# A change to a kernel

A Trainium2 kernel in Tile. Each change is traced through the code before it is run; then its result is given, and at the end why.

## The inputs

From the reference program:

~~~python
D_MODEL = 1024
BATCH = 1
SEQ = 512
DEPTH = 1
MOBA_HEADS = 8
MOBA_HEAD_DIM = 64
MOBA_WIDTH = MOBA_HEADS * MOBA_HEAD_DIM
MOBA_BLOCK = 256
MOBA_TOPK = 3
MOBA_QCHUNK = 128
HGRN_HEADS = 4
HGRN_KDIM = 128
HGRN_VDIM = 128
HGRN_WIDTH = HGRN_HEADS * HGRN_VDIM
HGRN_CHUNK = 64
LOG_DECAY_MASK = -1e4
EXP_CLIP = 30.0
REL_BUCKETS = 32
REL_MAX_DIST = 2048
PLE_DIM = 256
RMS_EPS = 1e-6
NEG_INF = -1e30
IN_COLS = (MOBA_WIDTH,) * 4 + (HGRN_HEADS * HGRN_KDIM,) * 2 + (HGRN_WIDTH,) * 2 + (D_MODEL,) * 2
IN_WIDTH = sum(IN_COLS)
kernel_name = 'hybrid_moba_hgrn2_gated_merge'
_drawn_inputs = setup_inputs
def setup_inputs(seed: int = 0) -> dict:
    key = jax.random.key(seed)
    ks = jax.random.split(key, 14)
    f32 = jnp.float32
    nrm = lambda k, shp: jax.random.normal(k, shp, f32)
    return {
        'x': nrm(ks[0], (BATCH, SEQ, D_MODEL)),
        'p': nrm(ks[1], (DEPTH, BATCH, SEQ, PLE_DIM)),
        'norm_gain': 1.0 + 0.05 * nrm(ks[2], (DEPTH, D_MODEL)),
        'w_in': nrm(ks[3], (DEPTH, D_MODEL, IN_WIDTH)) * D_MODEL ** -0.5,
        'q_norm_gain': 1.0 + 0.05 * nrm(ks[4], (DEPTH, MOBA_HEAD_DIM)),
        'k_norm_gain': 1.0 + 0.05 * nrm(ks[5], (DEPTH, MOBA_HEAD_DIM)),
        'rel_bias': 0.5 * nrm(ks[6], (REL_BUCKETS, MOBA_HEADS)),
        'hgrn_lb_logits': 0.1 * nrm(ks[7], (DEPTH, HGRN_HEADS * HGRN_KDIM)),
        'hgrn_out_gain': 1.0 + 0.05 * nrm(ks[8], (DEPTH, HGRN_WIDTH)),
        'w_up_a': nrm(ks[9], (DEPTH, MOBA_WIDTH, D_MODEL)) * MOBA_WIDTH ** -0.5,
        'w_up_b': nrm(ks[10], (DEPTH, HGRN_WIDTH, D_MODEL)) * HGRN_WIDTH ** -0.5,
        'w_out': nrm(ks[11], (DEPTH, D_MODEL, D_MODEL)) * D_MODEL ** -0.5,
        'w_ple': nrm(ks[12], (DEPTH, PLE_DIM, D_MODEL)) * PLE_DIM ** -0.5,
        'w_ple_gate': nrm(ks[13], (DEPTH, D_MODEL, D_MODEL)) * D_MODEL ** -0.5,
    }
def setup_inputs(seed=0):
    import zlib
    import numpy as np
    out = dict(_drawn_inputs(seed))
    spreads = {}
    factors = {'q_norm_gain': 8.0, 'k_norm_gain': 8.0, 'rel_bias': 3.077, 'hgrn_out_gain': 4.29}
    for name, (base, spread) in spreads.items():
        noise = np.random.default_rng([zlib.crc32(name.encode()), seed]).standard_normal(out[name].shape)
        drawn = base * np.exp(spread * noise) if base else spread * noise
        out[name] = jnp.asarray(drawn.astype(out[name].dtype))
    for name, factor in factors.items():
        out[name] = (out[name] * factor).astype(out[name].dtype)
    return out
~~~

## The kernel

This version passes the check below.

~~~python
import math
from contextlib import ExitStack
import numpy as np
import concourse.bass as bass
import concourse.tile as tile
from concourse import mybir
from concourse._compat import with_exitstack
from concourse.masks import make_identity
F32 = mybir.dt.float32
R = mybir.dt.float32r
I32 = mybir.dt.int32
AF = mybir.ActivationFunctionType
OP = mybir.AluOpType
AX = mybir.AxisListType
S = 512
D = 1024
KD = D // 128
NT = S // 128
HEADS = 8
HPAIRS = 4
GH = 4
PLE = 256
EPS = 1e-6
NEG = -1e30
LEVELS = (16, 8, 4, 2, 1)
STEPS = ((0, 1, 2), (3,))
PACE = (20.0, 21.0)
HP = 2.5
H0 = 8.0
HOP = 9.0
BESIDE = 30.0
LD = 2
LATE = 3
EARLY = (2, 3, 4, 5)
WARM = 9
XN = (0.6,) * 7 + (2.0, 0.6)
ORDER = [("bg", 0), ("ag", 0), ("bf", 1), ("bg", 1), ("ag", 1), ("gb", 0), ("bf", 2), ("gb", 1), ("gb", 2), ("bg", 2), ("ag", 2),
         ("gb", 3), ("bf", 3), ("gb", 4), ("gb", 5), ("bg", 3), ("ag", 3), ("ga", 0), ("ga", 1), ("gb", 6), ("gb", 7),
         ("ga", 4), ("ga", 2), ("ga", 3), ("ga", 5), ("ga", 6), ("ga", 7)] + [("ub", i) for i in range(KD)]
AHEAD = 150
FAR = 10
ENG = {mybir.EngineType.PE}
FIRST = {mybir.EngineType.Activation, mybir.EngineType.DVE, mybir.EngineType.SP}
NSMALL = 18
@with_exitstack
def hybrid_layer_kernel(
    ctx: ExitStack,
    tc: tile.TileContext,
    xT: bass.AP,
    xhead: bass.AP,
    pT: bass.AP,
    smalls: bass.AP,
    ed: bass.AP,
    masks: bass.AP,
    w_tok: bass.AP,
    w_tr: bass.AP,
    w_up: bass.AP,
    w_o: bass.AP,
    w_g: bass.AP,
    w_p: bass.AP,
    out: bass.AP,
):
    nc = tc.nc
    V, A, G, PE = nc.vector, nc.scalar, nc.gpsimd, nc.tensor
    cst = ctx.enter_context(tc.tile_pool(name="cst", bufs=1))
    sb = ctx.enter_context(tc.tile_pool(name="sb", bufs=1))
    psum = ctx.enter_context(tc.tile_pool(name="psum", bufs=1, space=bass.MemoryType.PSUM))
    ctx.enter_context(tc.manual_schedule(engines=ENG))
    scratch = ctx.enter_context(tc.tile_pool(name="scratch", bufs=2, space=bass.MemoryType.DRAM))
    BUFS = {"w": 2, "wh": 3, "wl": 3, "A": 16, "X": 16, "YB": 8, "H": 12, "T": 3, "Q": 4, "KT": 2, "SG": 4, "VV": 4, "s32": 1, "st": 1, "N": 1, "ps": 8}
    def unit(tag, name, dt=F32, shape=(128, 512)):
        return sb.tile(list(shape), dt, tag=tag, bufs=BUFS[tag], name=name)
    def bank(tag, name):
        return psum.tile([128, 512], F32, tag=tag, bufs={"mm": 3, "g": 2, "a": 3}[tag], name=name)
    now = [0.0]
    sides = []
    done = set()
    def spawn(gen, after=0.0):
        sides.append([now[0] + after, gen])
    def run_due():
        again = True
        while again:
            again = False
            for s_ in list(sides):
                w = s_[0]
                if callable(w):
                    if not w():
                        continue
                elif w > now[0]:
                    continue
                again = True
                try:
                    y = next(s_[1])
                    s_[0] = y if callable(y) else now[0] + y
                except StopIteration:
                    sides.remove(s_)
    def tick(us):
        now[0] += us
        run_due()
    def cost(us):
        now[0] += us
    def in_order(inst):
        tc.stamp_issue_order_token(inst.ins, "side")
    dense = []
    def held(inst):
        tc.add_manual_dep(inst.ins, dense[-1].ins.name,
                          mybir.DependencyInfo(mybir.DependencyClass.NoSync, mybir.DependencyReason.SCHED_ONLY))
        return inst
    def drain(name):
        while name not in done:
            tick(0.5)
    sm = cst.tile([128, NSMALL], F32, name="sm")
    mkf = cst.tile([128, 32 + 32 * len(LEVELS)], F32, name="mkf")
    xr = []
    def load_x(k0, k1):
        for k in range(k0, k1):
            t = unit("H", f"xr{k}")
            nc.sync.dma_start(t, xT[k])
            xr.append(t)
    pb = cst.tile([128, 9, 512], F32, name="pb")
    xfirst = pb[:, 0, 0:272]
    raw0 = unit("w", "wf0", shape=(128, 2, 512))
    A.preload_act_table_set("natural_log_exp_and_others")
    with tc.high_priority():
        nc.scalar.dma_start(sm, smalls)
    warm = bank("g", "warm")
    one = nc.const_aps.tensor(1.0, (128, 128), F32)
    for i in range(WARM):
        PE.matmul(warm[:, 0:128], one, one, start=True, stop=True)
    epsc = cst.tile([128, 1], F32, name="epsc")
    V.memset(epsc, EPS)
    onec = cst.tile([128, 1], F32, name="onec")
    V.memset(onec, 1.0)
    ident = cst.tile([128, 128], F32, name="ident")
    make_identity(nc, ident)
    sc = cst.tile([128, NT, 128], F32, name="sc")
    G.memset(sc, 0.0)
    gain = sm[:, 0:8]
    kgain = sm[:, 9:10]
    ogain = sm[:, 10:14]
    lbl = sm[:, 14:18]
    eye = mkf[:, 0:32]
    mk = mkf[:, 32:].bitcast(I32).rearrange("p (l t) -> p l t", l=len(LEVELS))
    qgain = cst.tile([128, 1], F32, name="qgain")
    lb = cst.tile([128, 6, GH], F32, name="lb")
    lbv, ln1mlb = lb[:, 3], lb[:, 5]
    def lower_bound():
        V.tensor_scalar(qgain, sm[:, 8:9], 0.125, None, op0=OP.mult)
        V.tensor_copy(lb[:, 0], lbl)
        V.tensor_sub(lb[:, 1], lbl, lb[:, 0])
        A.activation(lb[:, 1], lb[:, 1], AF.Exp)
        V.reciprocal(lb[:, 2], lb[:, 1])
        V.tensor_mul(lb[:, 2], lb[:, 1], lb[:, 2])
        V.tensor_sub(lb[:, 3], lb[:, 2], lb[:, 2])
        V.tensor_scalar(lb[:, 4], lb[:, 3], -1.0, 1.0, op0=OP.mult, op1=OP.add)
        A.activation(lb[:, 5], lb[:, 4], AF.Ln)
    def split(hi, lo, src):
        A.activation(hi, src, AF.Copy)
        V.tensor_tensor(lo, src, hi.bitcast(F32), op=OP.subtract)
    def scale_split(hi, lo, src, g):
        A.activation(hi, src, AF.Copy, scale=g)
        V.scalar_tensor_tensor(lo, src, g, hi.bitcast(F32), op0=OP.mult, op1=OP.subtract)
    wseq, wraw, wtile, wpos = [], [], [], [0]
    late = []
    def w_sequence():
        wseq.extend((w_tok[g, kp], 2, 512) for g, kp in ((2, 0), (3, 0), (2, 1), (2, 2), (2, 3), (3, 1), (3, 2), (3, 3)))
        wseq.extend([(w_tr[0], KD, 128), (w_tr[4], KD, 128)])
        wseq.extend((w_tok[g, kp], 2, 512) for g in (0, 1) for kp in range(4))
        for kind, i in ORDER:
            if kind == "bf":
                wseq.extend([(w_tr[i], KD, 128), (w_tr[4 + i], KD, 128)])
            elif kind == "ub":
                wseq.append((w_up[i, 1], 4, 128))
            else:
                wseq.append((w_tr[{"bg": 12, "ag": 8, "ga": 16, "gb": 24}[kind] + i], KD, 128))
        for n in range(KD):
            wseq.append((w_up[n, 0], 4, 128))
        late.append(len(wseq))
        for n in range(KD):
            wseq.append((w_o[n], KD, 128))
        for n in range(KD):
            wseq.append((w_g[n], KD, 128))
    w_sequence()
    def w_load(upto):
        while len(wraw) <= min(upto, len(wseq) - 1):
            ap, kn, cols = wseq[len(wraw)]
            if len(wraw) >= late[0] or len(wraw) in EARLY:
                raw = unit("VV", f"wf{len(wraw)}", shape=(128, 2, 512)).rearrange("p a b -> p (a b)").rearrange(
                    "p (k c) -> p k c", k=kn)
            else:
                raw = unit("w", f"wf{len(wraw)}", shape=(128, kn, cols))
            (G if len(wraw) >= FAR else nc.sync).dma_start(raw, ap)
            wraw.append(raw)
    def w_split(upto):
        while len(wtile) <= min(upto, len(wseq) - 1):
            i = len(wtile)
            w_load(i)
            ap, kn, cols = wseq[i]
            hi = unit("wh", f"wh{i}", R, (128, kn, cols))
            lo = unit("wl", f"wl{i}", R, (128, kn, cols))
            split(hi, lo, wraw[i])
            wtile.append((hi, lo))
    def weight(ap, ahead=LD):
        i = wpos[0]
        wpos[0] += 1
        assert wseq[i][0] is ap or str(wseq[i][0]) == str(ap), i
        w_load(i + ahead + (LATE if i + ahead + LATE >= late[0] else 0))
        w_split(i + ahead)
        return wtile[i]
    def mm3(ps, wh, wl, xh, xl, kn, us=0.227):
        n, tot = 0, 3 * kn
        for k in range(kn):
            for a, b in ((wh, xh), (wh, xl), (wl, xh)):
                dense.append(PE.matmul(ps, a[:, k, :], b[k], start=(n == 0), stop=(n == tot - 1)))
                n += 1
            tick(3 * us)
    def sigmoid(dst, src):
        A.activation(dst, src, AF.Exp, scale=-1.0)
        A.activation(dst, dst, AF.Ln, bias=onec[:, 0:1])
        A.activation(dst, dst, AF.Exp, scale=-1.0)
    def rsqrt(y, t, ms):
        A.activation(t, ms, AF.Ln, bias=epsc[:ms.shape[0], 0:1])
        A.activation(y, t, AF.Exp, scale=-0.5)
        V.scalar_tensor_tensor(t, ms, EPS, y, op0=OP.add, op1=OP.mult)
        V.tensor_tensor(t, t, y, op=OP.mult)
        V.tensor_scalar(t, t, -0.5, 1.5, op0=OP.mult, op1=OP.add)
        V.tensor_tensor(y, y, t, op=OP.mult)
    def token_sums(sq, tmp, scale):
        V.transpose(tmp, sq)
        part = sb.tile([128, 16], F32, tag="n16", bufs=2, name="npart")
        V.tensor_reduce(part, tmp.rearrange("p (j c) -> p j c", c=32), axis=AX.X, op=OP.add)
        quad = sb.tile([32, 16, 4], F32, tag="n64", bufs=2, name="nquad")
        for i in range(4):
            A.activation(quad[:, :, i], part[32 * i:32 * i + 32], AF.Copy, scale=scale)
        ms = sb.tile([32, 16], F32, tag="n16", bufs=2, name="nms")
        V.tensor_reduce(ms, quad, axis=AX.X, op=OP.add)
        return ms
    def token_factor(ms):
        y = sb.tile([32, 16], F32, tag="n16b", bufs=2, name="ny")
        t = sb.tile([32, 16], F32, tag="n16b", bufs=2, name="nt")
        rsqrt(y, t, ms)
        return y
    def token_spread(dst, y):
        wide = sb.tile([128, 16], F32, tag="n16", bufs=2, name="nwide")
        for i in range(4):
            A.activation(wide[32 * i:32 * i + 32], y, AF.Copy)
        V.transpose(dst, wide[:, :, None].to_broadcast([128, 16, 32]))
    wraw.append(raw0)
    with tc.high_priority():
        nc.sync.dma_start(xfirst, xhead)
        for i in range(2):
            nc.sync.dma_start(raw0[:, 0, 256 * i:256 * i + 256], wseq[0][0][:, 0, 256 * i:256 * i + 256])
        x0 = unit("H", "xr0")
        xr.append(x0)
        nc.sync.dma_start(x0[:, 256:512], xT[0][:, 256:512])
        raw1 = unit("w", "wf1", shape=(128, 2, 512))
        wraw.append(raw1)
        nc.sync.dma_start(raw1[:, 0], wseq[1][0][:, 0])
        load_x(1, 2)
        nc.sync.dma_start(raw0[:, 1], wseq[0][0][:, 1])
        nc.sync.dma_start(raw1[:, 1], wseq[1][0][:, 1])
        load_x(2, 3)
    gh, gl, xh, xl = [], [], [], []
    rt = cst.tile([128, NT], F32, name="rt")
    def x_gain(k0, k1):
        for k in range(k0, k1):
            h_ = unit("A", f"gh{k}", R)
            l_ = unit("A", f"gl{k}", R)
            scale_split(h_, l_, xr[k], gain[:, k:k + 1])
            gh.append(h_)
            gl.append(l_)
    def w_halves(i):
        hi = unit("wh", f"wh{i}", R, (128, 2, 512))
        lo = unit("wl", f"wl{i}", R, (128, 2, 512))
        wtile.append((hi, lo))
        for kk in range(2):
            if i == 0 and kk == 0:
                c0, c1 = slice(0, 256), slice(256, 512)
                V.tensor_copy(hi[:, 0, c0], raw0[:, 0, c0])
                yield
                A.activation(hi[:, 0, c1], raw0[:, 0, c1], AF.Copy)
                for c in (c0, c1):
                    V.tensor_tensor(lo[:, 0, c], raw0[:, 0, c], hi[:, 0, c].bitcast(F32), op=OP.subtract)
                yield
                continue
            A.activation(hi[:, kk], wraw[i][:, kk], AF.Copy)
            V.tensor_tensor(lo[:, kk], wraw[i][:, kk], hi[:, kk].bitcast(F32), op=OP.subtract)
            yield
    ssum = unit("H", "ssum")
    rstd = unit("H", "rstd")
    def x_square(k):
        if k == 0:
            A.activation(ssum, xr[0], AF.Square)
            return
        t = unit("H", f"xsq{k}")
        A.activation(t, xr[k], AF.Square)
        V.tensor_tensor(ssum, ssum, t, op=OP.add)
    def x_normalise(rstd):
        def scaled(k):
            if k < KD:
                V.scalar_tensor_tensor(xr[k], xr[k], gain[:, k:k + 1], rstd, op0=OP.mult, op1=OP.mult)
        scaled(0)
        scaled(1)
        yield XN[0]
        for k in range(KD):
            h_ = unit("X", f"xh{k}", R)
            l_ = unit("X", f"xl{k}", R)
            split(h_, l_, xr[k])
            xh.append(h_)
            xl.append(l_)
            scaled(k + 2)
            yield XN[k + 1]
        done.add("x")
    def proj_tr(i, name):
        ws = weight(w_tr[i])
        ps = bank("mm", name)
        mm3(ps, ws[0], ws[1], xh, xl, KD)
        return ps
    def prod_tok(banks, xh, xl, w, k, kk, t):
        wh, wl = w
        s_ = slice(t * 128, t * 128 + 128)
        for i, (a, b) in enumerate(((xh[k], wh), (xl[k], wh), (xh[k], wl))):
            dense.append(PE.matmul(banks[t], a[:, s_], b[:, kk, :], start=(k == 0 and i == 0), stop=(k == KD - 1 and i == 2)))
        tick(0.681)
    def tok_pair(banks, xh, xl, ws, kp, one_by_one=False):
        w2 = [weight(w) for w in ws]
        if one_by_one:
            order = [(k2, kk, t) for k2 in range(2) for t in range(NT) for kk in range(2)]
        else:
            order = [(k2, kk, t) for h2 in (0, 2) for t in (h2, h2 + 1) for k2 in range(2) for kk in range(2)]
        for k2, kk, t in order:
            prod_tok(banks, xh, xl, w2[k2], 2 * (kp + k2) + kk, kk, t)
    def proj_tok(g, name, xh, xl):
        banks = [bank("mm" if t else "a", f"{name}{t}") for t in range(NT)]
        for kp in (0, 2):
            tok_pair(banks, xh, xl, [w_tok[g, kp], w_tok[g, kp + 1]], kp, kp == 0 and name == "ak")
        return banks
    def proj_values(xh, xl):
        bi = [bank("mm" if t < 3 else "a", f"bi{t}") for t in range(NT)]
        av = [bank("a" if t < 2 else "g", f"av{t}") for t in range(NT)]
        start(0)
        wb, wa = weight(w_tok[2, 0], 0), weight(w_tok[3, 0], 0)
        wh, wl = wb
        c0, c1 = slice(0, 256), slice(256, 512)
        for a, b, c in ((xh, wh, c0), (xl, wh, c0), (xh, wh, c1), (xl, wh, c1), (xh, wl, c0), (xh, wl, c1)):
            for t in range(2):
                PE.matmul(bi[t][:, c], a[0][:, t * 128:t * 128 + 128], b[:, 0, c],
                          start=(a is xh and b is wh and c == c0), stop=False)
        tick(1.44)
        for t in (2, 3):
            prod_tok(bi, xh, xl, wb, 0, 0, t)
        for banks, w, k in ((av, wa, 0), (bi, wb, 1), (av, wa, 1)):
            for t in range(NT):
                prod_tok(banks, xh, xl, w, k, k, t)
        for kp in range(1, 4):
            start(kp)
            w = weight(w_tok[2, kp], 0)
            for kk, t in [(kk, t) for t in range(NT) for kk in range(2)] if kp == 3 else \
                    [(kk, t) for kk in range(2) for t in range(NT)]:
                prod_tok(bi, xh, xl, w, 2 * kp + kk, kk, t)
        return bi, av
    def proj_av(av, xh, xl):
        w = weight(w_tok[3, 1])
        for kk in range(2):
            for t in range(NT):
                prod_tok(av, xh, xl, w, 2 + kk, kk, t)
        tok_pair(av, xh, xl, [w_tok[3, 2], w_tok[3, 3]], 2)
    def values(banks, name, scale=None):
        v = []
        for t in range(NT):
            if t % 2 == 0:
                pair = unit("VV", f"{name}v{t}", shape=(128, 2, 512))
            v.append(pair[:, t % 2])
            A.activation(v[t], banks[t], AF.Copy, scale=1.0 if scale is None else scale[:, t:t + 1])
        return v
    def silu_block(i, name):
        ps = proj_tr(i, name)
        t = unit("SG", name + "s")
        sigmoid(t, ps)
        V.tensor_tensor(t, t, ps, op=OP.mult)
        done.add(name)
        return t
    hg = {}
    runs = [1000]
    def beside_attention():
        seen, until = runs[0], now[0] + BESIDE
        if seen < 1000:
            yield lambda: runs[0] > seen or now[0] >= until
    def hgrn_gates(h, F, Q):
        a = unit("H", f"ha{h}")
        A.activation(a, F, AF.Abs)
        A.activation(a, a, AF.Exp, scale=-1.0)
        A.activation(a, a, AF.Ln, bias=onec[:, 0:1])
        um = unit("H", f"hu{h}")
        in_order(V.tensor_scalar(um, F, -1.0, 30.0, op0=OP.mult, op1=OP.min))
        A.activation(um, um, AF.Exp)
        A.activation(um, um, AF.Ln, bias=onec[:, 0:1], scale=lbv[:, h:h + 1])
        V.scalar_tensor_tensor(a, F, 0.0, a, op0=OP.min, op1=OP.subtract)
        kb = unit("H", f"hk{h}")
        V.tensor_tensor(kb, a, F, op=OP.subtract)
        A.activation(kb, kb, AF.Exp, bias=ln1mlb[:, h:h + 1])
        V.tensor_tensor(a, a, um, op=OP.add)
        cum = um
        for c in range(NT):
            s_ = slice(c * 128, c * 128 + 128)
            V.tensor_tensor_scan(cum[:, s_], onec.to_broadcast([128, 128]), a[:, s_], 0.0, OP.mult, OP.add)
        q = a
        sigmoid(q, Q)
        V.tensor_tensor(q, q, Q, op=OP.mult)
        hg[h] = (kb, q, cum)
    def hgrn_intra(h):
        kb, q, cum = hg[h]
        def kq(b):
            x = unit("Q", f"hx{h}_{b}")
            n = S // (2 * b)
            def v(t, half):
                return t.rearrange("p (n two b) -> p n two b", two=2, b=b)[:, :, half, :]
            ref = v(cum, 0)[:, :, b - 1:b].to_broadcast([128, n, b])
            if b > 1:
                in_order(V.tensor_tensor(v(x, 0), ref, v(cum, 0), op=OP.subtract))
                V.tensor_tensor(v(x, 1), v(cum, 1), ref, op=OP.subtract)
                A.activation(x, x, AF.Exp)
                V.tensor_tensor(v(x, 0), v(kb, 0), v(x, 0), op=OP.mult)
            else:
                in_order(V.tensor_tensor(v(x, 1), v(cum, 1), v(cum, 0), op=OP.subtract))
                A.activation(v(x, 1), v(x, 1), AF.Exp)
                A.activation(v(x, 0), v(kb, 0), AF.Copy)
            V.tensor_tensor(v(x, 1), v(q, 1), v(x, 1), op=OP.mult)
            return x
        def queries(t, b):
            return t.rearrange("p (n two b) -> p n two b", two=2, b=b)[:, :, 1, :]
        def diag(dst, l, r, b=None):
            for c in range(NT):
                for g in range(4):
                    o = c * 128 + 32 * g
                    d, m = dst[32 * g:32 * g + 32, c, :], r[:, o:o + 32]
                    if b:
                        d, m = queries(d, b), queries(m, b)
                    PE.matmul(d, l[:, o:o + 32], m, start=True, stop=True)
            cost(0.25 if b else 0.4)
        s32 = unit("s32", f"s32{h}", shape=(128, NT, 32))
        def pred(li, src):
            def half(t):
                return t.rearrange("p c (n two b) -> p c n two b", two=2, b=LEVELS[li])[:, :, :, 1, :]
            V.copy_predicated(half(s32), half(mk[:, li, None, :].to_broadcast([128, NT, 32])), half(src))
        k64 = kq(64)
        yield HP
        k32 = kq(32)
        yield HP
        k1 = kq(1)
        yield HP
        k16 = kq(16)
        yield HP
        yield from beside_attention()
        lpb = bank("g", f"lpb{h}").rearrange("p (l c t) -> p l c t", l=4, c=NT)
        big = lpb[:, 2:4].rearrange("p l c t -> p (l c t)").rearrange("p (c t) -> p c t", c=NT)
        lpa = bank("g", f"lpa{h}").rearrange("p (l c t) -> p l c t", l=4, c=NT)
        for c in range(NT):
            for half in range(2):
                o, i = c * 128 + 32 * half, 64 * (c % 2) + 32 * half
                PE.matmul(big[i:i + 32, c // 2, :], k64[:, o:o + 32], k64[:, c * 128 + 64:c * 128 + 128],
                          start=True, stop=True)
        for c in range(NT):
            for half in range(2):
                o, i = c * 128 + 64 * half, 64 * (c % 2) + 32 * half
                PE.matmul(big[i:i + 32, 2 + c // 2, 0:32], k32[:, o:o + 32], k32[:, o + 32:o + 64], start=True, stop=True)
        cost(0.3)
        diag(lpb[:, 1], kb, q)
        diag(lpb[:, 0], k1, k1, 1)
        diag(lpa[:, 0], k16, k16, 16)
        V.tensor_tensor(s32, lpb[:, 1], eye[:, None, :].to_broadcast([128, NT, 32]), op=OP.mult)
        scv = sc.rearrange("p (i two) t -> p i two t", two=2)
        for par in range(2):
            i = 64 * par
            A.activation(scv[0:64, :, par, 64:128], big[i:i + 64, 0:2, :], AF.Copy)
            for half in range(2):
                j = 64 * half
                A.activation(scv[j:j + 32, :, par, j + 32:j + 64], big[i + 32 * half:i + 32 * half + 32, 2:4, 0:32], AF.Copy)
        pred(4, lpb[:, 0])
        yield HP
        nk = 3 * 128
        def turned_keys():
            kd = unit("KT", f"hkd{h}")
            cv = cum.rearrange("p (c t) -> p c t", c=NT)
            k3 = kd[:, :nk].rearrange("p (c t) -> p c t", c=3)
            held(V.tensor_tensor(k3, cv[:, 0:3, 127:128].to_broadcast([128, 3, 128]), cv[:, 0:3, :], op=OP.subtract))
            A.activation(kd[:, :nk], kd[:, :nk], AF.Exp)
            V.tensor_tensor(kd[:, :nk], kd[:, :nk], kb[:, :nk], op=OP.mult)
            kts = unit("KT", f"hkt{h}")
            V.transpose(kts[:, :nk].rearrange("p (b c k) -> p b c k", b=4, c=3),
                        kd[:, :nk].rearrange("p (c b k) -> p b c k", c=3, b=4))
            there = scratch.tile([128, 4, 96], F32, tag="turn", name=f"hkt{h}there")
            nc.sync.dma_start(there.rearrange("p b f -> p (b f)"), kts[:, :nk])
            for b in range(4):
                nc.sync.dma_start(kts[32 * b:32 * b + 32, :nk].rearrange("p (g f) -> p g f", g=4),
                                  there.rearrange("(g s) b f -> b s g f", g=4)[b])
            return kd, kts
        if h:
            kd, kts = turned_keys()
            yield HP
        ks = []
        for b in (8, 4, 2):
            ks.append(kq(b))
            yield HP
        if not h:
            kd, kts = turned_keys()
        yield 6.0 if h else 11.0
        A.activation(cum, cum, AF.Exp)
        V.tensor_tensor(q[:, 128:], q[:, 128:], cum[:, 128:], op=OP.mult)
        held(A.activation(kd[:, :nk].rearrange("p (c g k) -> p g c k", c=3, g=4),
                          kts[:, :nk].rearrange("p (g c k) -> p g c k", g=4, c=3), AF.Copy))
        yield from beside_attention()
        for i, k_ in enumerate(ks):
            diag(lpa[:, 1 + i], k_, k_, LEVELS[1 + i])
        for i in range(4):
            pred(i, lpa[:, i])
        for g in range(4):
            s_ = slice(32 * g, 32 * g + 32)
            A.activation(sc[s_, :, s_], s32[s_], AF.Copy)
        hg[h] += (kd,)
    def hgrn_out(h, vb, sbg):
        kb, q, cum, kd = hg[h][:4]
        hv = slice(h * 128, h * 128 + 128)
        dsp = bank("g", f"hds{h}")
        for c in range(3):
            PE.matmul(dsp[:, c * 128:c * 128 + 128], kd[:, c * 128:c * 128 + 128], vb[c][:, hv],
                      start=True, stop=True)
        cost(0.65)
        st = unit("st", f"st{h}", shape=(128, 3, 128))
        V.tensor_copy(st[:, 0], dsp[:, 0:128])
        for c in (1, 2):
            e = c * 128 + 127
            V.scalar_tensor_tensor(st[:, c], st[:, c - 1], cum[:, e:e + 1], dsp[:, c * 128:c * 128 + 128],
                                   op0=OP.mult, op1=OP.add)
        yield HOP
        op_ = bank("g", f"hop{h}")
        for c in range(NT):
            s_ = slice(c * 128, c * 128 + 128)
            PE.matmul(op_[:, s_], vb[c][:, hv], sc[:, c, :], start=True, stop=(c == 0))
            if c:
                PE.matmul(op_[:, s_], st[:, c - 1], q[:, s_], start=False, stop=True)
        cost(1.5)
        o = unit("YB", f"ho{h}")
        y = unit("N", f"hy{h}")
        A.activation(o, op_, AF.Square)
        gated = f"bg{h}" in done
        if gated:
            V.scalar_tensor_tensor(sbg[h], op_, ogain[:, h:h + 1], sbg[h], op0=OP.mult, op1=OP.mult)
        token_spread(y, token_factor(token_sums(o, y, 1.0 / 128)))
        if gated:
            V.tensor_tensor(sbg[h], sbg[h], y, op=OP.mult)
        else:
            V.scalar_tensor_tensor(o, op_, ogain[:, h:h + 1], y, op0=OP.mult, op1=OP.mult)
        hg[h] += (None if gated else o,)
    def hgrn_gated(h, sbg, res):
        yield lambda: f"bg{h}" in done and (h == 0 or f"yb{h - 1}" in done)
        sb_, o = sbg[h], hg[h][4]
        if o is not None:
            V.tensor_tensor(sb_, sb_, o, op=OP.mult)
        h_ = unit("YB", f"ybh{h}", R)
        l_ = unit("YB", f"ybl{h}", R)
        split(h_, l_, sb_)
        res.append((h_, l_))
        done.add(f"yb{h}")
    def hgrn_rest(h, vb, sbg, res):
        yield from hgrn_out(h, vb, sbg)
        yield from hgrn_gated(h, sbg, res)
    def recurrence(vb, sbg, res):
        for h in range(GH):
            yield lambda: h in hg
            if h == 0:
                yield H0
            yield from hgrn_intra(h)
            spawn(hgrn_rest(h, vb, sbg, res))
            yield HP
    def qk_norm(name, banks, g, res):
        hs = [unit("A", f"{name}h{i}", R) for i in range(HPAIRS)]
        ls = [unit("A", f"{name}l{i}", R) for i in range(HPAIRS)]
        raws = []
        ss = cst.tile([128, NT, HEADS], F32, name=name + "ss")
        y = cst.tile([128, NT, HEADS], F32, name=name + "y")
        t_ = cst.tile([128, NT, HEADS], F32, name=name + "t")
        for t in range(NT):
            raw = pb[:, (0 if name == "q" else 4) + t]
            A.activation(raw, banks[t], AF.Copy)
            sq = pb[:, ((8, 4, 5) if name == "q" else (8, 0, 1))[t % 3]]
            A.activation(sq, raw, AF.Square)
            V.tensor_reduce(ss[:, t], sq.rearrange("p (h d) -> p h d", h=HEADS), axis=AX.X, op=OP.add)
            raws.append(raw)
        V.tensor_scalar(ss, ss, 1.0 / 64, None, op0=OP.mult)
        rsqrt(y, t_, ss)
        for t in range(NT):
            r3 = raws[t].rearrange("p (h d) -> p h d", h=HEADS)
            V.tensor_tensor(r3, r3, y[:, t, :, None].to_broadcast([128, HEADS, 64]), op=OP.mult)
        yield 14.0
        for i in range(HPAIRS):
            tp = bank("a", f"{name}tp{i}")
            for t in range(NT):
                PE.transpose(tp[:, t * 128:t * 128 + 128], raws[t][:, i * 128:i * 128 + 128], ident)
            cost(0.44)
            with tc.high_priority(offset=AHEAD):
                scale_split(hs[i], ls[i], tp, g)
            res.append((hs[i], ls[i]))
            yield 1.3
        done.add(name)
    def attention(qn, kn, va, sags, res):
        def place(qb, j):
            return {0: (j, 0), 1: (2, 256 * j), 2: (j, 128), 3: (j, 0)}[qb]
        def tiles(step):
            return 2 + (len(STEPS[step]) > 1)
        Z0, PT0 = (3, 2), (6, 4)
        def scores(hp, step):
            (qh, ql), (kh, kl) = qn[hp], kn[hp]
            nt = tiles(step)
            sps = [bank("a", f"s{hp}{step}{i}") for i in range(nt)]
            extra = bank("mm", f"s{hp}{step}x") if nt > 2 else None
            def where(qb, j):
                b_, o = place(qb, j)
                return (extra, 0) if (qb, j) == (1, 1) else (sps[b_], o)
            for qb in STEPS[step]:
                nk = 128 * (qb + 1)
                for i in range(3):
                    for j in range(2):
                        js = slice(64 * j, 64 * j + 64)
                        b_, o = where(qb, j)
                        PE.matmul(b_[:, o:o + nk], (qh, ql, qh)[i][js, qb * 128:qb * 128 + 128], (kh, kh, kl)[i][js, :nk],
                                  start=(i == 0), stop=(i == 2))
            cost(sum(3 * max(0.107, (qb + 1) * 0.0538) for qb in STEPS[step]))
            return where
        def softmax(hp, step, T, where):
            nt = tiles(step)
            z = pb[:, Z0[step]:Z0[step] + nt].rearrange("p t f -> p (t f)").rearrange("p (b t f) -> p b t f", b=4, t=nt)
            with tc.high_priority(offset=AHEAD):
                left = [sum(place(qb, j)[0] == b for qb in STEPS[step] for j in range(2)) for b in range(nt)]
                for qb, j in [(qb, j) for qb in STEPS[step] for j in range(2)]:
                    b_, o = place(qb, j)
                    nk = 128 * (qb + 1)
                    p_ = pb[:, b_, o:o + nk]
                    st = unit("ps", f"ps{hp}{qb}{j}", shape=(128, 4))
                    s_, so = where(qb, j)
                    in_order(V.tensor_tensor_reduce(p_, s_[:, so:so + nk], T[j][:, nk - 1::-1], -1.0, 3e38,
                                                    OP.add, OP.min, st[:, 0:1]))
                    A.activation(p_, p_, AF.Exp, bias=st[:, 0:1], scale=-1.0, accum_out=st[:, 1:2])
                    V.reciprocal(st[:, 2:3], st[:, 1:2])
                    A.activation(p_, p_, AF.Copy, scale=st[:, 2:3])
                    left[b_] -= 1
                    if left[b_] == 0:
                        V.transpose(z[:, :, b_, :].rearrange("p b (n c) -> p b n c", c=32),
                                    pb[:, b_].rearrange("p (n b c) -> p b n c", b=4, c=32))
            return z
        def sorted_groups(step, z):
            nt = tiles(step)
            pt = pb[:, PT0[step]:PT0[step] + nt].rearrange("p t f -> p (t f)").rearrange("p (a t f) -> p a t f", a=4, t=nt)
            with tc.high_priority(offset=AHEAD):
                for a in range(4):
                    for b in range(4):
                        nc.sync.dma_start(pt[32 * b:32 * b + 32, a], z[32 * a:32 * a + 32, b])
            return pt.rearrange("p a t (n c) -> p a (t n) c", c=32)
        def out_values(hp, pts):
            o = bank("mm", f"o{hp}")
            for step, pt in enumerate(pts):
                for qb in STEPS[step]:
                    qs = slice(qb * 128, qb * 128 + 128)
                    for kb in range(qb + 1):
                        for j in range(2):
                            h0 = hp * 128 + 64 * j
                            b_, o0 = place(qb, j)
                            PE.matmul(o[64 * j:64 * j + 64, qs], va[kb][:, h0:h0 + 64], pt[:, :, 4 * b_ + o0 // 128 + kb, :],
                                      start=(kb == 0), stop=(kb == qb))
            cost(1.5)
            sag = sags[hp]
            V.tensor_tensor(sag, o, sag, op=OP.mult)
            h_ = unit("A", f"yah{hp}", R)
            l_ = unit("A", f"yal{hp}", R)
            split(h_, l_, sag)
            res.append((h_, l_))
            done.add(f"ya{hp}")
        while not {"q", "k"} <= done:
            yield lambda: {"q", "k"} <= done
        yield 3.0
        runs[0] = 0
        NS = len(STEPS)
        steps = [(hp, i) for hp in range(HPAIRS) for i in range(NS)]
        T, pts = {}, {}
        for n in range(len(steps) + 1):
            if n >= 1:
                yield PACE[steps[n - 1][1]]
            if n < len(steps):
                hp, i = steps[n]
                if i == 0:
                    for j in range(2):
                        t = unit("T", f"bias{hp}{j}")
                        row = ed[2 * hp + j:2 * hp + j + 1, :]
                        held(nc.sync.dma_start(t, bass.AP(tensor=row.tensor, offset=row.offset,
                                                          ap=[[1, 128], [1, 512]])))
                        T[hp, j] = t
                where = scores(hp, i)
            if n >= 1 and steps[n - 1][1] == NS - 1:
                ho = steps[n - 1][0]
                while f"ag{ho}" not in done:
                    yield lambda: f"ag{ho}" in done
                out_values(ho, [pts.pop(n - NS + i_) for i_ in range(NS)])
            if n < len(steps):
                pts[n] = sorted_groups(i, softmax(hp, i, [T[hp, 0], T[hp, 1]], where))
            runs[0] += 1
        runs[0] += 1000
    def start(kp):
        if kp == 0:
            h_ = unit("A", "gh0", R)
            l_ = unit("A", "gl0", R)
            gh.append(h_)
            gl.append(l_)
            w0, w1 = w_halves(0), w_halves(1)
            next(w0)
            scale_split(h_[:, 0:256], l_[:, 0:256], xfirst[:, 0:256], xfirst[:, 256:257])
            next(w0)
            scale_split(h_[:, 256:512], l_[:, 256:512], xr[0][:, 256:512], gain[:, 0:1])
            t = unit("H", "xr3")
            V.memset(t[:, 0:1], 0.0)
            next(w1)
            nc.sync.dma_start(t, xT[3])
            xr.append(t)
            x_gain(1, 2)
            next(w0)
            w_load(2)
            load_x(4, 6)
            nc.sync.dma_start(x0[:, 0:256], xT[0][:, 0:256])
            next(w1)
            w_load(3)
            load_x(6, KD)
            x_gain(2, 3)
            w_split(2)
        elif kp == 1:
            x_gain(3, 4)
            x_square(0)
            x_square(1)
            x_gain(4, 5)
            w_load(4)
            w_split(3)
            x_square(2)
            x_gain(5, 6)
        elif kp == 2:
            x_square(3)
            x_gain(6, 7)
            w_load(5)
            w_split(4)
            x_square(4)
            x_gain(7, 8)
            x_square(5)
            x_square(6)
            x_square(7)
        else:
            ms = token_sums(ssum, unit("H", "xtr"), 1.0 / D)
            w_split(5)
            y = token_factor(ms)
            for i in range(4):
                A.activation(rt[32 * i:32 * i + 32], y.rearrange("p (c i) -> p c i", i=4)[:, :, i], AF.Copy)
            token_spread(rstd, y)
            w_split(6)
            nc.sync.dma_start(mkf[:, 0:32], masks[:, 0:32])
            nc.sync.dma_start(mkf[:, 32:], masks[:, 32:])
    ya, yb, qn, kn, sags, sbgs = [], [], [], [], [], []
    with tc.manual_schedule(engines=FIRST):
        bi, av = proj_values(gh, gl)
    vb = values(bi, "bi", rt)
    with tc.manual_schedule(engines={mybir.EngineType.DVE}):
        norm = x_normalise(rstd)
        spawn(norm, next(norm))
        proj_av(av, gh, gl)
        drain("x")
    va = values(av, "av", rt)
    lower_bound()
    spawn(recurrence(vb, sbgs, yb))
    def head(i):
        f_ = proj_tr(i, f"bf{i}")
        q_ = proj_tr(4 + i, f"bq{i}")
        hgrn_gates(i, f_, q_)
    head(0)
    spawn(qk_norm("q", proj_tok(0, "aq", xh, xl), qgain[:, 0:1], qn))
    spawn(qk_norm("k", proj_tok(1, "ak", xh, xl), kgain, kn))
    spawn(attention(qn, kn, va, sags, ya))
    def up(i, n, ys, name):
        ws = weight(w_up[n, i])
        ps = bank("mm", name)
        mm3(ps, ws[0], ws[1], [y[0] for y in ys], [y[1] for y in ys], 4)
        return ps
    sg = {}
    for kind, i in ORDER:
        if kind == "bf":
            head(i)
        elif kind == "bg":
            sbgs.append(silu_block(12 + i, f"bg{i}"))
        elif kind == "ag":
            sags.append(silu_block(8 + i, f"ag{i}"))
        elif kind == "ub":
            drain(f"yb{GH - 1}")
            ps = up(1, i, yb, f"ub{i}")
            V.tensor_tensor(sg["gb", i], ps, sg["gb", i], op=OP.mult)
        else:
            ps = proj_tr({"ga": 16, "gb": 24}[kind] + i, f"{kind}{i}")
            sg[kind, i] = unit("A" if kind == "ga" and i < 4 else "H", f"s{kind}{i}")
            sigmoid(sg[kind, i], ps)
    mh, ml = [], []
    for n in range(KD):
        ga, gb = sg["ga", n], sg["gb", n]
        drain(f"ya{HPAIRS - 1}")
        ps = up(0, n, ya, f"ua{n}")
        h_ = unit("YB", f"mh{n}", R)
        l_ = unit("A", f"ml{n}", R)
        with tc.high_priority(offset=AHEAD):
            V.tensor_tensor(ga, ps, ga, op=OP.mult)
            V.tensor_tensor(ga, ga, gb, op=OP.add)
            split(h_, l_, ga)
        mh.append(h_)
        ml.append(l_)
    hh, hl, hf = [], [], []
    for n in range(KD):
        ws = weight(w_o[n])
        xres = unit("T", f"xres{n}")
        nc.sync.dma_start(xres, xT[n])
        ps = bank("mm", f"h{n}")
        mm3(ps, ws[0], ws[1], mh, ml, KD)
        t = unit("H", f"hf{n}")
        V.tensor_tensor(t, ps, xres, op=OP.add)
        h_ = unit("X", f"hh{n}", R)
        l_ = unit("X", f"hl{n}", R)
        split(h_, l_, t)
        hh.append(h_)
        hl.append(l_)
        hf.append(t)
    ph, pl = [], []
    for k in range(2):
        t = unit("A", f"pf{k}")
        for i in range(2 - k):
            w = 256 * (1 + k)
            nc.sync.dma_start(t[:, w * i:w * i + w], pT[:, k, w * i:w * i + w])
        h_ = unit("A", f"ph{k}", R)
        l_ = unit("A", f"pl{k}", R)
        split(h_, l_, t)
        ph.append(h_)
        pl.append(l_)
    for n in range(KD):
        if n % 2 == 0:
            pw = pb[:, n // 2].rearrange("p (a b c) -> p a b c", a=2, b=2)
            nc.sync.dma_start(pw, w_p[n // 2])
            pwh = unit("SG", f"pwh{n}", R, (128, 2, 2, 128))
            pwl = unit("T", f"pwl{n}", R, (128, 2, 2, 128))
            split(pwh, pwl, pw)
        ws = weight(w_g[n])
        pe = bank("a", f"pe{n}")
        parts = 1 if n < KD - 1 else 2
        w = 512 // parts
        for i in range(parts):
            s_ = slice(i * w, i * w + w)
            def ple():
                mm3(pe[:, s_], pwh[:, n % 2], pwl[:, n % 2], [a[:, s_] for a in ph], [a[:, s_] for a in pl], 2)
            last = i == 1
            if not last:
                ple()
            ps = bank("mm", f"g{n}_{i}")
            mm3(ps[:, :w], ws[0], ws[1], [a[:, s_] for a in hh], [a[:, s_] for a in hl], KD)
            if last:
                ple()
            t = unit("Q", f"sg{n}_{i}")
            A.activation(t[:, :w], ps[:, :w], AF.Sigmoid)
            V.tensor_tensor(t[:, :w], t[:, :w], pe[:, s_], op=OP.mult)
            V.tensor_tensor(t[:, :w], t[:, :w], hf[n][:, s_], op=OP.add)
            nc.sync.dma_start(out[n][:, s_], t[:, :w])
def _blocks(w, kn):
    n = w.shape[1] // 128
    return w.reshape(kn, 128, n, 128).transpose(2, 1, 0, 3)
def _bucket(n):
    if n < 16:
        return n
    return min(31, 16 + int(math.log(n / 16) / math.log(128) * 16))
def kernel(**inputs):
    import numpy as _np
    import concourse.bacc as _bacc
    import concourse.tile as _tile
    from concourse import mybir as _mybir
    from concourse.bass_utils import run_bass_kernel_spmd as _run
    g = {n: _np.asarray(a) for n, a in inputs.items()}
    w_in = g["w_in"][0]
    col = lambda i: w_in[:, 512 * i:512 * i + 512]
    tok = _np.stack([col(i).reshape(4, 2, 128, 512).transpose(0, 2, 1, 3) for i in (0, 1, 6, 2)])
    tr = _blocks(_np.concatenate([col(5), col(4), col(3), col(7), w_in[:, 4096:]], axis=1), KD)
    up = _np.stack([_blocks(g["w_up_a"][0], 4), _blocks(g["w_up_b"][0], 4)], axis=1)
    wple = _blocks(g["w_ple"][0], 2).reshape(4, 2, 128, 2, 128).transpose(0, 2, 1, 3, 4)
    fm = lambda v: v.reshape(-1, 128).T
    smalls = _np.concatenate([
        fm(g["norm_gain"][0]),
        _np.concatenate([g["q_norm_gain"][0]] * 2)[:, None],
        _np.concatenate([g["k_norm_gain"][0]] * 2)[:, None],
        fm(g["hgrn_out_gain"][0]), fm(g["hgrn_lb_logits"][0])], axis=1)
    ed = _np.full((HEADS, 640), NEG, _np.float32)
    ed[:, 127:639] = g["rel_bias"].T[:, [_bucket(r) for r in range(512)]]
    i32 = _np.arange(32)
    mk = _np.zeros((128, len(LEVELS), 32), _np.float32)
    for li, b in enumerate(LEVELS):
        l = b.bit_length() - 1
        m = (((i32[:, None] >> l) ^ (i32[None, :] >> l)) == 1) & (i32[None, :] > i32[:, None])
        mk[:, li, :] = _np.tile(m, (4, 1))
    eye = _np.tile(_np.eye(32, dtype=_np.float32), (4, 1))
    ins = [
        ("xT", g["x"][0].T.reshape(KD, 128, S)),
        ("xhead", _np.concatenate([g["x"][0, :256, :128].T, _np.repeat(g["norm_gain"][0, :128, None], 16, axis=1)], axis=1)),
        ("pT", g["p"][0, 0].T.reshape(2, 128, S).transpose(1, 0, 2)),
        ("smalls", smalls), ("ed", ed),
        ("masks", _np.concatenate([eye, mk.reshape(128, -1)], axis=1)),
        ("w_tok", tok), ("w_tr", tr), ("w_up", up), ("w_o", _blocks(g["w_out"][0], KD)),
        ("w_g", _blocks(g["w_ple_gate"][0], KD)), ("w_p", wple),
    ]
    nc = _bacc.Bacc("TRN2", target_bir_lowering=False, num_devices=1)
    arrays, args = {}, []
    for name, a in ins:
        a = _np.ascontiguousarray(a)
        arrays[f"in_{name}_dram"] = a
        args.append(nc.dram_tensor(f"in_{name}_dram", a.shape, _mybir.dt.from_np(a.dtype), kind="ExternalInput").ap())
    args.append(nc.dram_tensor("out_0_dram", (KD, 128, S), F32, kind="ExternalOutput").ap())
    with _tile.TileContext(nc, schedule_with_timeline_sim=True) as tc:
        hybrid_layer_kernel(tc, *args)
    r = _run(nc, [arrays], core_ids=[0])
    got = _np.asarray(r.results[0]["out_0_dram"]).reshape(1, D, S)
    return _np.ascontiguousarray(got.transpose(0, 2, 1))
~~~

## The check

Each version is built for the chip and then run in the instruction-level simulator with its race detector on. The run must end, and the outputs must be finite and agree with the reference within bounds. A version can fail by a data race, a semaphore race, a deadlock, NaN or inf, wrong values, a read of memory that it has not written, or a refusal by the build. The simulator fills memory that was never written with NaN and refuses most reads of bytes that still belong to an earlier tile. Tile gives a tile its slot at its first write; tiles of one tag take their slots in the order in which the code first writes them, while other ready work may be reordered; a deadlock over slots is found when the kernel is built.

## Change 1, to the kernel above

~~~diff
--- before.py
+++ after.py
@@ -106,6 +106,12 @@
         tc.add_manual_dep(inst.ins, dense[-1].ins.name,
                           mybir.DependencyInfo(mybir.DependencyClass.NoSync, mybir.DependencyReason.SCHED_ONLY))
         return inst
+    def held_from(us, insts, until=None):
+        def later():
+            for inst in insts if until not in done else []:
+                held(inst)
+            yield 0.0
+        spawn(later(), us)
     def drain(name):
         while name not in done:
             tick(0.5)
@@ -504,11 +510,12 @@
             yield HP
         if not h:
             kd, kts = turned_keys()
-        yield 6.0 if h else 11.0
+        yield 6.0 if h else 16.0
         A.activation(cum, cum, AF.Exp)
         V.tensor_tensor(q[:, 128:], q[:, 128:], cum[:, 128:], op=OP.mult)
-        held(A.activation(kd[:, :nk].rearrange("p (c g k) -> p g c k", c=3, g=4),
-                          kts[:, :nk].rearrange("p (g c k) -> p g c k", g=4, c=3), AF.Copy))
+        turned = A.activation(kd[:, :nk].rearrange("p (c g k) -> p g c k", c=3, g=4),
+                              kts[:, :nk].rearrange("p (g c k) -> p g c k", g=4, c=3), AF.Copy)
+        held(turned) if h == 0 else held_from(5.0, [turned], f"hds{h}")
         yield from beside_attention()
         for i, k_ in enumerate(ks):
             diag(lpa[:, 1 + i], k_, k_, LEVELS[1 + i])
@@ -522,6 +529,7 @@
         kb, q, cum, kd = hg[h][:4]
         hv = slice(h * 128, h * 128 + 128)
         dsp = bank("g", f"hds{h}")
+        done.add(f"hds{h}")
         for c in range(3):
             PE.matmul(dsp[:, c * 128:c * 128 + 128], kd[:, c * 128:c * 128 + 128], vb[c][:, hv],
                       start=True, stop=True)
~~~

### Trace

1. Hunks in order.
 - Hunk 1 adds `held_from(us, insts, until)`. It spawns a generator that, `us` later, calls `held(inst)` unless `until` is in `done`. It touches no memory.
 - Hunk 2 changes head 0's pause from 11.0 to 16.0. It names the copy from `kts` to `kd` (tag "KT", 2 slots) `turned`. For h=0 it holds the copy at once; for h=1..3 it calls `held_from(5.0, [turned], f"hds{h}")`.
 - Hunk 3 adds `done.add(f"hds{h}")` after `dsp = bank("g", ...)` and before the first matmul that reads `kd`.

2. Python semantics. `for inst in insts if until not in done else []` parses as a conditional iterable, evaluated when the generator first runs. `spawn` appends to `sides` while `run_due` walks `list(sides)`, a copy. `spawn(later(), us)` stores a number, so `w > now[0]` works. After `yield 0.0` the entry becomes due again and ends in StopIteration, which removes it. `held` returns the instruction and `held_from` returns None; neither value is used. `turned.ins` exists just as in the old nested `held(A.activation(...))`. This closes.

3. Does the late edge make a cycle? The edge makes `turned` follow `dense[-1]`, a matmul traced after `turned`. PE is in `ENG`, so its order is the traced order. The readers of `kd` are `PE.matmul(dsp[...], kd[...], vb[c]...)`. If `dense[-1]` came after those matmuls, `turned` would wait on a matmul queued behind its own reader: a deadlock. The guard is `done.add(f"hds{h}")`, which precedes those matmuls with no yield between. Either `later` fires before they are traced, and `dense[-1]` is ahead of them on PE, or it adds nothing. The direct cycle closes.

4. Indirect cycle: can any PE instruction traced between `turned` and `later` need `turned`?
 - After `turned` comes `yield from beside_attention()`. If it does not wait, the diag matmuls and `spawn(hgrn_rest(...))` follow in the same pass. `run_due` loops with `again` true and starts `hgrn_out` immediately, so "hds" is done before the 5 us pass, and no edge is added.
 - If it waits, what is traced meanwhile is main projections, `scores`, `out_values`, softmax and possibly `hgrn_gates` of another head. None reads `kd` or `kts`.
 - `turned` also governs the release of `kts`. The next KT tile is head h+1's `kd`, written in `turned_keys`. That belongs to the same `recurrence` generator, which does not reach h+1 until intra(h) has ended and five HP pauses have passed. By then "hds{h}" is in `done`.
 - ACT is outside `ENG`, so `turned` waiting on the ready list does not block other ACT work. The "side" token is not stamped on it.
 No path leads from `turned` back to that `dense[-1]`.

5. Slots of "H" (12), since head 0 now ends later: could `gb3` need a slot that head 0 frees only later in PE order? Count from `spawn(recurrence(...))` as 0. A `proj_tr` is 24 × 0.227 = 5.45 us, so `head(0)` ends at 10.9. With H0=8 the intra begins at 18.9. Four HP pauses lead to the lpb/lpa matmuls near 28.9. About 1.2 of cost, then HP and three more, put `turned_keys` near 40. The pause of 16 puts `turned` near 56 and hds0 at once after; hop0 comes near 66.
 The main path: `aq` and `ak` take 21.8 each, ending near 55 plus costs. Then bg0 (about 62), ag0 (68), bf1 with its q (79), bg1, ag1, gb0, bf2 and more. Heads 0..2 take 9 slots and gb0..gb2 three; `gb3` comes far later than 66. Head 0's `q` and `cum` readers are traced well before. This closes with tens of microseconds spare.

6. Does the shift alter the order of "g" banks (2 slots)? hop0 is hds0 + 9.0. Head 1's intra waits on `yield lambda: h in hg`, true near 79, after hop0 near 66. For later heads, lpb{h+1} is at least 2.5 + 10 = 12.5 after the intra ends, against 9.0 for hop{h}; single `cost` jumps are at most 1.5. Order lpb, lpa, hds, hop per head is kept. `sc` is rewritten for head 1 only after hop0's reads are traced.

7. Does attention catch head 0? `runs[0] = 0` needs the k normalisation: spawned near 55, 14.0 plus four times about 1.7, then 3.0, so near 79. Head 0's second `beside_attention` is at about 56 with `runs[0]` at 1000: it does not wait. `held(turned)` for h=0 uses an already traced `dense[-1]`, as before.

8. A branch depends on the timing: `gated = f"bg{h}" in done`. Now hop0 is near 66 and bg0 is done. Is `sbg[0]` there? `silu_block` adds the name, returns, and `sbgs.append` runs before the next tick, so yes. The gated branch multiplies `op_ * ogain * sbg`, then by `y`, the same product reassociated. It has one PSUM input, `op_`, which suits the Trainium skill's PSUM page: a VectorE instruction may take at most one tensor input from PSUM. `hg[h] += (None,)` gives index 4, and `hgrn_gated` tests `o is not None`. Values stand.

9. Does the edge weaken synchronisation? It is NoSync, an order hint only. The DMA write of `kts`, the read by `turned`, and the hds matmuls' read of `kd` keep their traced dependencies. The write to `kd` still follows the DVE reads of old `kd` by the transpose. No race arises.

10. Whether the builder accepts an edge to an instruction traced later: the edge is recorded by name and scheduling happens on leaving the context, so nothing printed rejects an acyclic one. That remains the unproved part.

11. Weighing: no new memory access, no new operand, and slot orders are kept. The riskiest item is the forward edge on `turned`, closed by `done.add(f"hds{h}")` before the matmuls that read `kd`. The forecast is a pass, with a small remainder for a deadlock found at build.

Verdict before the run: it passes the check (chance of passing: 88 in 100).

### Result

The version passed the check.

## Why change 1 passed

A near version deadlocked:

~~~text
DeadlockException: Deadlock detected!
Tile wf64_3832 (needed by I-3833, InstDMACopy from kernel.py::198) is waiting for a slot of tag 'VV' of pool 'sb' (bufs=4); all of that tag's slots are held by avv0_532, avv2_535, biv0_393, biv2_396.
Tile wh32_2105 (needed by I-2107, InstActivation from kernel.py::164) is waiting for a slot of tag 'wh' of pool 'sb' (bufs=3); all of that tag's slots are held by wh29_1812, wh30_1859, wh31_1894.
Tile wf34_2232 (needed by I-2233, InstDMACopy from kernel.py::198) is waiting for a slot of tag 'w' of pool 'sb' (bufs=2); all of that tag's slots are held by wf32_2103, wf33_2150.
[cut]
~~~

From that version to this one:

~~~diff
--- before.py
+++ after.py
@@ -107,7 +107,7 @@
                           mybir.DependencyInfo(mybir.DependencyClass.NoSync, mybir.DependencyReason.SCHED_ONLY))
         return inst
-    def held_from(us, insts):
+    def held_from(us, insts, until=None):
         def later():
-            for inst in insts:
+            for inst in insts if until not in done else []:
                 held(inst)
             yield 0.0
@@ -516,5 +516,5 @@
         turned = A.activation(kd[:, :nk].rearrange("p (c g k) -> p g c k", c=3, g=4),
                               kts[:, :nk].rearrange("p (g c k) -> p g c k", g=4, c=3), AF.Copy)
-        held_from(5.0 if h else 0.0, [turned])
+        held(turned) if h == 0 else held_from(5.0, [turned], f"hds{h}")
         yield from beside_attention()
         for i, k_ in enumerate(ks):
@@ -530,4 +530,5 @@
         hv = slice(h * 128, h * 128 + 128)
         dsp = bank("g", f"hds{h}")
+        done.add(f"hds{h}")
         for c in range(3):
             PE.matmul(dsp[:, c * 128:c * 128 + 128], kd[:, c * 128:c * 128 + 128], vb[c][:, hv],
~~~

The riskiest line is `held_from(5.0, [turned], f"hds{h}")`. It makes the ScalarE copy follow whatever matmul is `dense[-1]` five units later. PE follows traced order, and the hds matmuls read the `kd` that `turned` writes, so an edge to a matmul traced behind them closes a loop. That rule comes from the code. `done.add(f"hds{h}")` stands before those matmuls with no yield between, and `until not in done` then adds no edge. If `later` runs first, its matmul is already ahead of them on PE.

The near version had neither. Where `beside_attention` waits less than five units, hds is traced first, dense projections follow, and the unguarded edge points behind hds. Head 0 with 0.0 was not the trouble: `later` enters `sides` before `hgrn_rest`, and the intervening diag matmuls are not in `dense`. The fault is therefore in a head above 0. Head 1 is likely, but the message names no head and no copy.

The message fits. `biv0` and `biv2` hold `VV` slots and are read by the hds matmuls. `wh29`, `wh30` and `wh31` stay held, and index 29 is bg2, so PE stopped no later than that block's products. The waits on `wf34`, `wh32` and `wf64` are likely consequences. In the starting kernel `held` ran at once, so its `dense[-1]` was already ahead of hds on PE.

On a chip. No chip run of this version is shown, and a pass in the simulator leaves that open.

The trace in hindsight. The forecast was right. Step 3 decided it: it derived the deadlock that an edge behind the hds matmuls would cause, and closed it with `done.add(f"hds{h}")`. Step 4 traced both outcomes of `beside_attention` correctly but miscounted: "five HP pauses have passed" before the next `KT` tile is written. The true count is six: one in `recurrence`, four after k64, k32, k1 and k16, and one before `turned_keys()`. The conclusion is unharmed. Step 10 rested on a guess about the builder accepting an edge to an instruction traced later. The pass shows the build accepts the edges this version records; how many fired is not printed. The timeline of steps 5 to 7 is approximate, and the pass contradicts none of its order claims.

To carry over. When a scheduling edge is added later than its instruction and points at the newest matmul of an in-order engine, check that no matmul reading that instruction's result can be traced before the edge is added, for every head and every length of the wait between.
